# A change to a kernel

A Trainium2 kernel in raw Bass. Each change is traced through the code before it is run; then its result is given, and at the end why.

## The inputs

From the reference program:

~~~python
D_MODEL = 2048
BATCH = 1
SEQ = 256
DEPTH = 1
MIX_WIDTH = D_MODEL
DIFF_WIDTH = MIX_WIDTH // 2
MLA_WIDTH = MIX_WIDTH - DIFF_WIDTH
DIFF_HEAD_DIM = 64
DIFF_V_DIM = 2 * DIFF_HEAD_DIM
DIFF_HEADS = DIFF_WIDTH // DIFF_V_DIM
DIFF_ROT_DIM = DIFF_HEAD_DIM // 4
ROPE_THETA = 500000.0
LAMBDA_INIT_STD = 0.1
MLA_V_DIM = 128
MLA_HEADS = MLA_WIDTH // MLA_V_DIM
MLA_NOPE_DIM = 128
MLA_ROPE_DIM = 64
MLA_ROPE_THETA = 10000.0
Q_LORA_RANK = D_MODEL // 4
KV_LORA_RANK = D_MODEL // 8
D_FF = 4 * D_MODEL
Q_BLOCK = 128
NORM_EPS = 1e-6
N_MOD = 6
DIFF_Q_COLS = DIFF_HEADS * 2 * DIFF_HEAD_DIM
DIFF_K_COLS = DIFF_HEADS * 2 * DIFF_HEAD_DIM
DIFF_V_COLS = DIFF_HEADS * DIFF_V_DIM
IN_COLS = DIFF_Q_COLS + DIFF_K_COLS + DIFF_V_COLS + Q_LORA_RANK + KV_LORA_RANK + MLA_ROPE_DIM
HEAD_DIM = 128
MOBA_HEADS = 8
MOBA_BLOCK = 256
MOBA_TOPK = 3
DSA_HEADS = 8
IDX_HEADS = 16
IDX_DIM = 64
DSA_TOPK_MAX = 256
D_FF_2 = 4 * D_MODEL
ROPE_THETA_2 = 10000.0
Q_CHUNK = 32
RMS_EPS = 1e-6
def setup_inputs(seed=0):
    out = dict(first_inputs(seed))
    for name, value in second_inputs(seed + 1).items():
        if name != "x":
            out[name + "_2"] = value
    return out
def setup_inputs(seed=0):
    import zlib
    import numpy as np
    out = dict(_drawn_inputs(seed))
    spreads = {}
    factors = {'g_norm_mix': 5.476,
     'lambda_q1': 3.966,
     'lambda_k1': 5.527,
     'lambda_q2': 8.0,
     'lambda_k2': 8.0,
     'g_diff_sub': 4.765,
     'g_q_a': 8.0,
     'g_kv_a': 6.742,
     'g_norm_ffn': 2.827,
     'g_pre_mix_2': 2.905,
     'g_post_mix_2': 16.339,
     'g_pre_ffn_2': 49.662,
     'g_post_ffn_2': 89.151}
    for name, (base, spread) in spreads.items():
        noise = np.random.default_rng([zlib.crc32(name.encode()), seed]).standard_normal(out[name].shape)
        drawn = base * np.exp(spread * noise) if base else spread * noise
        out[name] = __import__('jax').numpy.asarray(drawn.astype(out[name].dtype))
    for name, factor in factors.items():
        out[name] = (out[name] * factor).astype(out[name].dtype)
    return out
~~~

## The kernel

This version passes the check below. Parts that the changes do not touch are left out, as marked.

~~~python
from contextlib import ExitStack
import numpy as np
import concourse.bass as bass
from concourse import mybir
ALU = mybir.AluOpType
ACT = mybir.ActivationFunctionType
AX = mybir.AxisListType
F32 = mybir.dt.float32
F32R = mybir.dt.float32r
I32 = mybir.dt.int32
P = 128
D = 2048
S = 256
QT = S // P
KT = D // P
# ... lines 16 to 31 left out
NC = 512
CHUNK = CK * NC
FULL, HALF = KT // CK, KT // CK // 2
# ... lines 35 to 37 left out
ADA = 2
N_MOD = 6
# ... lines 40 to 45 left out
    first, chunk, group = {}, 0, 0
    for name, groups, chunks in phases:
        first[name] = (chunk, group)
        chunk, group = chunk + chunks, group + groups
    first["end"] = (chunk, group)
    return first
def constants():
    def turn(dim, half, width=P):
        m = np.zeros((P, P), np.float32)
        for j in range(P):
            r = j % dim
            if r < half:
                m[j + half, j] = -1.0
            elif r < 2 * half:
                m[j - half, j] = 1.0
        return m
# ... lines 62 to 94 left out
NORMS = [("mix", 16), ("qlat", 4), ("kvlat", 2), ("ffn", 16), ("final", 16), ("premix", 16), ("post", 16),
         ("preffn", 16), ("postffn", 16)]
SPLIT_NORMS = ("mix", "qlat", "kvlat", "ffn", "premix", "preffn")
def build(nc, A, out, at):
    first = plan()
# ... lines 100 to 103 left out
    w_ada = [flat("w_ada"), flat("w_ada_2")]
    tiled = {k: flat(k).rearrange("(t p) n -> p t n", p=P) for k in
             ("w_in", "w_q_b", "w_kv_b", "w_out", "w_ff1", "w_ff2", "w_in_2", "w_moba_out_2", "w_dsa_out_2", "w_o_2",
              "w_ff1_2", "w_ff2_2")}
    ctx = ExitStack()
    with ctx:
        def sb(name, shape, dt=F32):
            return ctx.enter_context(nc.sbuf_tensor(name, shape, dt))
        def sem(name):
# ... lines 113 to 118 stand in the diff
        ada_ring = [sb(f"ada_ring{i}", [P, D // ADA]) for i in range(ADA)]
        cross = sb("cross", [P, 4, S])
        consts = sb("consts_sb", [P, at["inv_d"][1]])
        vecs = sb("vecs", [P, VECS])
        mods = sb("mods", [P, 2 * N_MOD * KT])
        silu = sb("silu", [P, 3 * KT])
        cols = sb("cols", [P, 8, KT])
        small = sb("small", [P, 2, 4, 4])
        neg_lam = sb("neg_lam", [P, 1])
        gain = sb("gain", [P, 1])
        tables = sb("tables", [P, 4, S])
        wi = sb("wi", [P, QT, IDX_HEADS])
        top8 = sb("top8", [P, QT, 8])
        work = sb("work", [P, 7, 4 * S])
        with nc.sbuf_tensor("proj", [P, 56, S], F32) as proj:
            pass
        y = sb("y", [P, KT, S])
        f_acts = sb("f_acts", [P, KT, 2 * S], F32R)
        ps = ctx.enter_context(nc.psum_tensor("ps", [P, 8, 512], F32))
        def const(name):
            a, b = at[name]
            return consts[:, a:b]
        ident, ones = const("ident"), const("ones")
        q_st = work[:, 0, :].rearrange("p (j n) -> p j n", n=S)
        second_st = work[:, 1, :].rearrange("p (j n) -> p j n", n=S)
        v_st = work[:, 2, :].rearrange("p (t n) -> p t n", n=NC)
        scores = [work[:, 3 + t, :].rearrange("p (j n) -> p j n", n=S) for t in range(QT)]
        pT = work[:, 5:7, :].rearrange("p t (j n) -> p t j n", n=S)
        ada_acc = lambda a: work[:, 2 * a:2 * a + 2, :].rearrange("p a n -> p (a n)")
# ... lines 148 to 155 stand in the diff
        lam_work = work[:, 5, 768:1024]
        pos_i = cross[0:1, 0, :].bitcast(I32)
        pos_f = cross[0:1, 1, :]
        pos = work[:, 4, 0:S]
        ang = [work[:, 4, (1 + k) * S:(2 + k) * S] for k in range(3)]
        norm_tmp = proj[:, 32:48, :]
        sq_sum, sq_piece = proj[:, 48:52, :], [proj[:, 52:56, :], cross]
        start_ring = [proj[:, 16 + 8 * k:24 + 8 * k, :].rearrange("p t n -> p (t n)") for k in range(START)]
        DQ, DK, DV, QL, KL, KPE, VM, QN, QR, KN = 0, 8, 16, 24, 28, 52, 24, 32, 40, 44
        MQ, MK, MV, SQ, SK, SV, QI = 0, 8, 16, 24, 32, 40, 48
        GA, GB = 8, 32
        vtok = lambda tile: proj[:, tile:tile + 8, :].rearrange("p (t a) n -> p t (a n)", t=QT)
        xtok = lambda: proj[:, 0:16, :].rearrange("p (t a) n -> p t (a n)", t=QT)
        out_tok = proj[:, 16:32, :].rearrange("p (t a) n -> p t (a n)", t=QT)
        consts_landed, x_landed, out_stored = sem("consts_landed"), sem("x_landed"), sem("out_stored")
        raw_landed = [sem(f"raw_landed{i}") for i in range(RAW)]
        start_landed = [sem(f"start_landed{i}") for i in range(START)]
        ada_landed = [sem(f"ada_landed{i}") for i in range(ADA)]
        hi_ready, lo_ready, weights_used = sem("hi_ready"), sem("lo_ready"), sem("weights_used")
        group_out = sem("group_out")
        squared, ff_hi, gate_exp, gate_plus, gated = (sem(n) for n in ("squared", "ff_hi", "gate_exp", "gate_plus", "gated"))
        relued = sem("relued")
# ... lines 178 to 183 stand in the diff
            sem(n) for n in ("pos_ready", "pos_spread", "pos_copied", "pool_step", "angle_ready", "sin_ready"))
        x_turned, x_ready = sem("x_turned"), sem("x_ready")
        dve_link = sem("dve_link")
        sq_ready, sq_added, sum_spread, normed, n_hi, acts_ready = (
            sem(n) for n in ("sq_ready", "sq_added", "sum_spread", "normed", "n_hi", "acts_ready"))
        mean_ready, root_taken = sem("mean_ready"), sem("root_taken")
        x_updated = sem("x_updated")
        turned, rope_step, roped, staged, q_staged, scored, masked, row_max, neg_max, exp_done, inv_sum, second_scaled, probs_ready = (
            sem(n) for n in ("turned", "rope_step", "roped", "staged", "q_staged", "scored", "masked", "row_max", "neg_max", "exp_done",
                             "inv_sum", "second_scaled", "probs_ready"))
        p_turned, pT_ready, pv_done, o_stored = (sem(n) for n in ("p_turned", "pT_ready", "pv_done", "o_stored"))
        dn_sq, dn_sum, dn_diagonal, dn_spread, dn_normed, dn_hi = (
            sem(n) for n in ("dn_sq", "dn_sum", "dn_diagonal", "dn_spread", "dn_normed", "dn_hi"))
        o_hi, o_split = sem("o_hi"), sem("o_split")
        wi_turned, wi_copied, ix_scored, ix_relu, ix_summed = (
            sem(n) for n in ("wi_turned", "wi_copied", "ix_scored", "ix_relu", "ix_summed"))
        y_turned, y_copied = sem("y_turned"), sem("y_copied")
        PARTS = {first[p][0] + c: k for p, k in (("kvlat", 2), ("qb", 4), ("ki2", 2)) for c in range(FULL)}
# ... lines 202 to 206 left out
        def out_banks(g, tiles=4):
            return ps[:, 2 * (g % 2):2 * (g % 2) + 2, :].rearrange("p b (j n) -> p (b j) n", n=S)[:, 0:tiles, :]
# ... lines 209 to 212 left out
        for name, tiles in NORMS:
# ... lines 214 to 216 left out
        for name, tiles in NORMS:
# ... lines 218 to 220 left out
        for name, tiles in NORMS:
# ... lines 222 to 228 left out
        def _(sp):
            def load(dst, src):
                sp.dma_start(dst, src).then_inc(consts_landed, 16)
# ... lines 232 to 243 left out
            def start_tile(u, n, seg, row):
                if n is not None:
                    sp.wait_ge(ada_used, n)
                sp.dma_start(start_ring[u], w_ada[0][row, seg * D:(seg + 1) * D]).then_inc(start_landed[u], 16)
# ... lines 248 to 254 left out
            def chunk(n, d, *parts):
                if n >= RAW:
                    sp.wait_ge(lo_ready, n - RAW + 1 + d)
                for dst, src in parts:
                    sp.dma_start(dst, src).then_inc(raw_landed[n % RAW], 16)
# ... lines 260 to 273 left out
            groups(first["v1"][0], 0, w, 4 * NC, FULL)
# ... lines 275 to 320 left out
        def _(pool):
            step = [0]
            def segment(n0, w, seg):
                half = D // ADA
                def tile(k, d):
                    for u in range(ADA):
                        pool.wait_ge(ada_used, ADA * (k - 1) + u + 1 + d * ADA)
                        rows = slice(0, P) if isinstance(d, int) else bass.ds(d * P + (k - n0) * P, P)
                        pool.dma_start(ada_ring[u][:, :], w[rows, seg * D + u * half:seg * D + (u + 1) * half])\
                            .then_inc(ada_landed[u], 16)
# ... lines 331 to 345 left out
            for k, inv in enumerate(("inv_m", "inv_d")):
                link(nc.gpsimd.tensor_scalar(ang[0], pos, const(inv), None, ALU.mult))
                for s, lead in enumerate((0.25, 0.0)):
# ... lines 349 to 352 left out
                    src = ang[0]
                    for c in (c1, c2, c3):
                        link(nc.gpsimd.tensor_scalar(ang[2], ang[1], -c, None, ALU.mult))
                        link(nc.gpsimd.tensor_tensor(a, src, ang[2], ALU.add))
                        src = a
                    link(nc.gpsimd.tensor_scalar(a, a, lead * TWO_PI, EDGE, ALU.add, ALU.min))
                    step[0] += 1
# ... lines 360 to 366 stand in the diff
            def split_chunk(n, d=0):
                if n >= END:
                    return
                act.wait_ge(raw_landed[n % RAW], landed(n) + d * (16 // RAW))
                if n >= SPLIT:
                    act.wait_ge(weights_used, n - SPLIT + 1 + d)
                nc.scalar.activation(hi[n % SPLIT][:, :], raw[n % RAW][:, :], ACT.Copy).then_inc(hi_ready, 1)
            def group(n, g, per=FULL, d=0, dg=0, kind="plain", up=0, dup=0, tile=None, batches={}, after={}):
                for c in range(per):
                    split_chunk(n + c + SPLIT, d)
                    if c in after:
                        after[c]()
                    if c in batches:
                        index_relu(batches[c])
                if kind == "up":
                    act.wait_ge(acts_ready, split0["ffn" if up < 4 * QUARTERS else "preffn"] + 4)
                    act.wait_ge(squared, up + 1 + dup)
                    nc.scalar.activation(f_acts[:, tile, 0:S], cross[:, :, :], ACT.Copy).then_inc(ff_hi, 1)
                if kind == "gate":
                    act.wait_ge(weights_used, n + per + d)
                    act.wait_ge(group_out, g + dg)
                    nc.scalar.activation(cross[:, :, :], out_banks(g), ACT.Exp, scale=-1.0).then_inc(gate_exp, 1)
            def index_relu(b):
# ... lines 390 to 392 left out
                nc.scalar.activation([q_st, second_st][b % 2], ps[:, 6:8, :].rearrange("p b (j n) -> p (b j) n", n=S), ACT.Relu)\
                    .then_inc(ix_relu, 1)
            def square(name, q, src):
# ... lines 396 to 399 left out
                nc.scalar.activation(dst[:, 0:b - a, :], src[:, a:b, :], ACT.Square).then_inc(sq_ready, 1)
# ... lines 401 to 418 left out
            def norm_split(name, tile0=0, shift=None):
                tiles, p0 = norm_tiles[name], split0[name]
                for q in range(-(-tiles // 4)):
                    a, b = 4 * q, min(4 * q + 4, tiles)
                    act.wait_ge(normed, p0 + q + 1)
                    if shift is None:
                        nc.scalar.activation(acts[:, tile0 + a:tile0 + b, 0:S], norm_tmp[:, a:b, :], ACT.Copy).then_inc(n_hi, 1)
                    else:
                        for t in range(a, b):
                            last = nc.scalar.activation(acts[:, tile0 + t, 0:S], norm_tmp[:, t, :], ACT.Identity,
# ... lines 429 to 435 left out
            for t in range(QT):
                for q in range(4):
                    act.wait_ge(x_turned, 4 * t + q + 1)
                    nc.scalar.activation(xT[:, 4 * q:4 * q + 4, t * P:(t + 1) * P],
                                         ps[:, 4 * t + q, :].rearrange("p (j n) -> p j n", n=P), ACT.Copy).then_inc(x_ready, 1)
            act.wait_ge(x_ready, 4 * QT)
            for q in range(4):
                square("mix", q, xT)
# ... lines 444 to 463 stand in the diff
            n0, g0 = first["qb"]
            for u in range(4):
                group(n0 + 2 * u, g0 + u, 2)
            n0, g0 = first["kvb"]
            for u in range(2):
                group(n0 + 2 * u, g0 + 2 * u, 2)
            act.wait_ge(group_out, first["out1"][1])
            def attention(kind, q0, v0):
                it0, its = KINDS[kind]
                per = 2 if kind == "diff" else 4
                with act.Fori(it0 + 1, it0 + 1 + its) as step:
                    i = step - (it0 + 1)
                    act.wait_ge(group_out, first["out1" if kind in ("diff", "mla") else "gates"][1])
                    nc.scalar.activation(v_st[:, :, 0:per * P], vtok(v0)[:, :, bass.ds(i * (per * P), per * P)], ACT.Copy)\
                        .then_inc(staged, 1)
                    for t in range(QT):
                        s = ps[:, 2 * t:2 * t + 2, :].rearrange("p b (j n) -> p (b j) n", n=S)
# ... lines 481 to 487 left out
                    for t in range(QT):
                        act.wait_ge(p_turned, i * 2 + (2 * it0 + t + 1))
                        nc.scalar.activation(pT[:, :, 0:per, t * P:(t + 1) * P],
                                             ps[:, 4 + 2 * t:6 + 2 * t, :].rearrange("p k (j n) -> p k j n", n=P)[:, :, 0:per, :],
                                             ACT.Copy).then_inc(pT_ready, 1)
                    act.wait_ge(group_out, first["out1" if kind in ("diff", "mla") else "gates"][1])
                    act.wait_ge(pv_done, step)
                    nc.scalar.activation(proj[:, bass.ds(i * per + q0, per), :],
                                         ps[:, 4:4 + per // 2, :].rearrange("p b (j n) -> p (b j) n", n=S), ACT.Copy).then_inc(o_stored, 1)
            act.wait_ge(mod_ready, 4)
            attention("diff", DQ, DV)
            act.wait_ge(o_stored, 4)
            for h in range(2):
                nc.scalar.activation(work[:, h, :], proj[:, DQ + 4 * h:DQ + 4 * h + 4, :], ACT.Square).then_inc(dn_sq, 1)
            root(head_root, head_mean)
            for h in range(2):
                act.wait_ge(dn_normed, h + 1)
                nc.scalar.activation(acts[:, 4 * h:4 * h + 4, 0:S], work[:, 4 + h, :].rearrange("p (j n) -> p j n", n=S), ACT.Copy).then_inc(dn_hi, 1)
            act.wait_ge(o_split, 1)
            attention("mla", QN, VM)
            def split_o(tile, src, m):
                act.wait_ge(o_stored, m)
                for h in range(0, 8, 4):
                    nc.scalar.activation(acts[:, tile + h:tile + h + 4, 0:S], src[:, h:h + 4, :], ACT.Copy).then_inc(o_hi, 1)
# ... lines 512 to 514 left out
            act.wait_ge(mod_ready, 5)
# ... lines 516 to 537 left out
            act.wait_ge(mod_ready, 8)
# ... lines 539 to 551 left out
            act.wait_ge(mod_ready, 10)
# ... lines 553 to 561 left out
            for q in range(4):
                nc.scalar.activation(acts[:, 4 * q:4 * q + 4, 0:S], proj[:, GA + 4 * q:GA + 4 * q + 4, :], ACT.Copy).then_inc(o_hi, 1)
# ... lines 564 to 569 left out
            act.wait_ge(mod_ready, 11)
# ... lines 571 to 573 left out
            for q in range(4):
                for t in range(QT):
                    act.wait_ge(y_turned, QT * q + t + 1)
                    nc.scalar.activation(out_tok[:, t, q * 512:(q + 1) * 512], ps[:, 4 * t + q, :], ACT.Copy).then_inc(y_copied, 1)
        @block.vector
        def _(dve):
# ... lines 580 to 584 left out
                dve.wait_ge(dve_link, links[0])
            def split_chunk(n, d=0):
                if n >= END:
                    return
                dve.wait_ge(hi_ready, n + 1 + d)
                V.tensor_tensor(lo[n % SPLIT][:, :], raw[n % RAW][:, :], hi[n % SPLIT][:, :].bitcast(F32), ALU.subtract)\
                    .then_inc(lo_ready, 1)
            def ada(u, n, place, d=0, dcol=None):
# ... lines 593 to 609 stand in the diff
                                ps[:, 7, :].rearrange("p (c j n) -> p n j c", c=4, j=4)[:, 0],
                                vecs[:, b:b + KT].rearrange("p (j c) -> p j c", c=4), ALU.add).then_inc(mod_ready, 1)
            def finish(seg):
                dve.wait_ge(seg_reduced, seg + 1)
                b = VEC["b_ada"] + seg * KT
                V.tensor_tensor(mods[:, seg * KT:(seg + 1) * KT], ps[:, 5 + seg % 3, 0:KT], vecs[:, b:b + KT], ALU.add).then_inc(mod_ready, 1)
            def group(n, g, per=FULL, d=0, dg=0, tiles=4, adas=(), out=None, middle=None, batches={}):
                halves = ADA * len(adas)
                for c in range(per):
                    split_chunk(n + c + SPLIT, d)
                    for h in range(c * halves // per, (c + 1) * halves // per):
                        ada(h % ADA, *adas[h // ADA])
                    if middle is not None and c == MIDDLE + 1:
                        middle()
                    if c - 1 in batches:
                        index_sum(batches[c - 1])
                dve.wait_ge(weights_used, n + per + d)
                out(out_banks(g, tiles))
            def plain(dst):
                def run(left):
                    V.tensor_copy(dst, left).then_inc(group_out, 1)
                return run
            def values(dst):
                def run(left):
                    V.tensor_copy(dst, left.rearrange("p (t j) n -> p t (j n)", t=QT)).then_inc(group_out, 1)
                return run
            def residual(tiles, gate):
                def run(left):
                    for j, tile in enumerate(tiles):
# ... lines 639 to 672 left out
            def loop(phase, pairs, out, per=FULL, n_ada=0, m0=0, place=0):
                n0, g0 = first[phase]
                with dve.Fori(0, pairs) as i:
                    for u in range(2):
                        adas = [(m0 + u * n_ada + k, place, i * (2 * n_ada), i * (2 * n_ada)) for k in range(n_ada)]
# ... lines 678 to 703 left out
            def norm_split(name, src, scale, shift, tile0=0):
                tiles, p0 = norm_tiles[name], split0[name]
# ... lines 706 to 730 left out
            cos_m, sin_m, cos_d, sin_d = (tables[:, k, :] for k in range(4))
            cos128, sin128, cos64, sin64 = (const(n) for n in ("cos128", "sin128", "cos64", "sin64"))
            ropes = [0]
            def rope(x, cos, sin):
                k, n = ropes[0], x.shape[1]
                ropes[0] += 1
                rot = ps[:, 4:6, :].rearrange("p b (j n) -> p (b j) n", n=S)[:, 0:n, :]
                dve.wait_ge(turned, k + 1)
                V.tensor_tensor(cross[:, 0:n, :], rot, spread(sin, n), ALU.mult).then_inc(rope_step, 1)
                V.tensor_tensor(x, x, spread(cos, n), ALU.mult).then_inc(rope_step, 1)
                dve.wait_ge(rope_step, 2 * k + 2)
                V.tensor_tensor(x, x, cross[:, 0:n, :], ALU.add).then_inc(roped, 1)
                dve.wait_ge(roped, k + 1)
# ... lines 744 to 746 left out
            V.tensor_copy(vecs[:, :], ps[:, 0, 0:VECS]).then_inc(vecs_ready, 1)
# ... lines 748 to 756 left out
            V.tensor_copy(silu_wide[:, :, :], silu[:, 0:KT].unsqueeze(2).to_broadcast([P, KT, 32])).then_inc(wide_ready, 1)
# ... lines 758 to 761 left out
            V.tensor_copy(pos, ps[:, 1, 0:S]).then_inc(pos_copied, 1)
            dve.wait_ge(lam_spread, 1)
            V.tensor_copy(neg_lam[:, :], ps[:, 2, 0:1]).then_inc(lam_ready, 1)
            for q in range(4):
                add_squares("mix", q)
            root("mix")
            finish_row(0)
# ... lines 769 to 797 stand in the diff
                def q_heads(left, u=u):
                    V.tensor_copy(proj[:, QN + 2 * u:QN + 2 * u + 2, :], left[:, 0:2, :])
# ... lines 800 to 806 stand in the diff
                    rope(proj[:, QR:QR + 4, :], cos_m, sin_m)
                group(n0 + 2 * u, g0 + 2 * u, 2, out=plain(proj[:, KN + 4 * u:KN + 4 * u + 4, :]))
                values(vtok(VM)[:, :, u * NC:(u + 1) * NC])(out_banks(g0 + 2 * u + 1))
            def attention(kind, q0, second0=None, mask=None, between=None):
                it0, its = KINDS[kind]
                per = 2 if kind == "diff" else 4
                def step(i):
                    if second0 is not None:
                        V.tensor_copy(second_st[:, 0:2, :], proj[:, bass.ds(i * 2 + second0, 2), :])
                    V.tensor_copy(q_st[:, 0:per, :], proj[:, bass.ds(i * per + q0, per), :]).then_inc(q_staged, 1)
# ... lines 817 to 819 left out
                    for t in range(QT):
                        at_t = 2 * it0 + t + 1
                        s = ps[:, 2 * t:2 * t + 2, :].rearrange("p b (j n) -> p (b j) n", n=S)
# ... lines 823 to 869 left out
            for h in range(2):
                dve.wait_ge(dn_spread, h + 1)
                V.scalar_tensor_tensor(work[:, 4 + h, :], proj[:, DQ + 4 * h:DQ + 4 * h + 4, :].rearrange("p j n -> p (j n)"), gain[:, 0:1],
                                       ps[:, 1 + 2 * h:3 + 2 * h, :].rearrange("p b n -> p (b n)"), ALU.mult, ALU.mult).then_inc(dn_normed, 1)
# ... lines 874 to 880 left out
            def split_o(tile, src, k):
                for h in range(0, src.shape[1], 4):
                    dve.wait_ge(o_hi, k + h // 4 + 1)
                    V.tensor_tensor(acts[:, tile + h:tile + h + 4, S:2 * S], src[:, h:h + 4, :],
                                    acts[:, tile + h:tile + h + 4, 0:S].bitcast(F32), ALU.subtract).then_inc(o_split, 1)
# ... lines 886 to 895 left out
            dve.wait_ge(mod_ready, 5)
# ... lines 897 to 918 left out
            with dve.Fori(0, QUARTERS - 1) as q:
                def tiles(k0):
# ... lines 921 to 936 left out
            dve.wait_ge(mod_ready, 6)
# ... lines 938 to 949 left out
            dve.wait_ge(mod_ready, 8)
# ... lines 951 to 966 left out
            def rotated_groups(phase, phase_v, q0, v0, m0, start=None, batches=lambda g: {}):
                n0, g0 = first[phase]
                for g in range(4):
                    group(n0 + FULL * g, g0 + g, out=plain(proj[:, q0 + 4 * g:q0 + 4 * g + 4, :]), adas=[(m0 + g, 2)], batches=batches(g),
                          middle=(lambda: rope(proj[:, q0 + 4 * g - 4:q0 + 4 * g, :], cos128, sin128)) if g else start)
                n0, g0 = first[phase_v]
                for u in range(2):
                    group(n0 + FULL * u, g0 + u, out=values(vtok(v0)[:, :, u * NC:(u + 1) * NC]), batches=batches(4 + u),
                          adas=[(m0 + 4 + 2 * u + k, 2) for k in range(2)],
                          middle=None if u else lambda: rope(proj[:, q0 + 12:q0 + 16, :], cos128, sin128))
# ... lines 977 to 979 left out
            for u in range(2):
                group(n0 + FULL * u, g0 + u, out=plain(proj[:, QI + 4 * u:QI + 4 * u + 4, :]),
                      middle=(lambda: rope(proj[:, QI:QI + 4, :], cos64, sin64)) if u else None)
# ... lines 983 to 987 left out
            def start_index():
                rope(tables[:, 3:4, :], cos64, sin64)
                dve.wait_ge(wi_turned, 1)
                V.tensor_copy(wi[:, :, :], ps[:, 6, 0:QT * IDX_HEADS].rearrange("p (t h) -> p t h", t=QT)).then_inc(wi_copied, 1)
# ... lines 992 to 997 left out
            dve.wait_ge(mod_ready, 10)
# ... lines 999 to 1033 left out
            def post(name, g, seg, k, after=lambda q: None):
                link(V.tensor_tensor(cols[:, k, :], mods[:, seg * KT:(seg + 1) * KT], vecs[:, VEC[g]:VEC[g] + KT], ALU.mult))
                root(name)
                for q in range(4):
# ... lines 1038 to 1042 left out
                    after(q)
            post("post", "g_post_mix_2", 8, 3, lambda q: add_squares("preffn", q - 1) if q > 0 else None)
            total("preffn", 3)
            finish(10)
            dve.wait_ge(mod_ready, 11)
# ... lines 1048 to 1052 left out
            clear(11, 0, 11)
# ... lines 1054 to 1059 left out
            finish(11)
            dve.wait_ge(mod_ready, 12)
            post("postffn", "g_post_ffn_2", 11, 5)
        @block.tensor
        def _(pe):
            M = nc.tensor.matmul
            def free(g, dg=0):
                if g >= 2:
                    pe.wait_ge(group_out, g - 1 + dg)
            def product(h, l, right, out, start, stop):
# ... lines 1070 to 1076 stand in the diff
                    slot = (n + c) % SPLIT
                    if fresh and CK * c in fresh:
                        pe.wait_ge(*fresh[CK * c])
                    pe.wait_ge(lo_ready, n + c + 1 + d)
                    h = hi[slot][:, 0:CK * width].rearrange("p (t n) -> p t n", n=width)
                    l = lo[slot][:, 0:CK * width].rearrange("p (t n) -> p t n", n=width)
                    for t in range(CK):
                        k = CK * c + t
                        for j, at in enumerate(places):
                            js = slice(j * P, min((j + 1) * P, width))
                            last = product(h[:, t, js], l[:, t, js], src[:, tile0 + k, :], out[0:js.stop - js.start, at, :],
                                           k == 0 and at % 2 == 0, k == CK * per - 1 and (at % 2 == 1 or at + 1 not in places))
                    last.then_inc(weights_used, 1)
                    if middle is not None and c == MIDDLE:
# ... lines 1091 to 1096 stand in the diff
                for t in range(QT):
                    xh, xl = acts[:, k, t * P:(t + 1) * P], acts[:, k, S + t * P:S + (t + 1) * P]
                    M(out(t), xh, hw, start=start, stop=False)
# ... lines 1100 to 1106 stand in the diff
                    pe.wait_ge(lo_ready, n + c + 1)
                    h = hi[slot][:, :].rearrange("p (t n) -> p t n", n=NC)
                    l = lo[slot][:, :].rearrange("p (t n) -> p t n", n=NC)
                    for t in range(CK):
                        k = CK * c + t
                        last = value_product(lambda q: ps[:, 2 * (g % 2) + q, :], k, h[:, t, :], l[:, t, :], k == 0, k == KT - 1)
                    last.then_inc(weights_used, 1)
                    if middle is not None and c == MIDDLE:
# ... lines 1115 to 1120 stand in the diff
                    for u in range(2):
                        group(n0 + u * per, g0 + u, per, i * (2 * per), i * 2, tile0=tile0, fresh=fresh if u == 0 else None)
            turns = [0]
            def turn(matrix, x, g):
                k, n = turns[0], x.shape[1]
                turns[0] += 1
                if k > 0:
                    pe.wait_ge(roped, k)
                pe.wait_ge(group_out, g + 1)
                for b in range(0, n, 2):
                    m = min(2, n - b)
                    last = M(ps[:, 4 + b // 2, 0:m * S], const(matrix), x[:, b:b + m, :], start=True, stop=True)
                last.then_inc(turned, 1)
            def reduce_segment(seg, acc):
                pe.wait_ge(ada_used, ADA * KT * (seg + 1))
                if seg >= 3:
                    pe.wait_ge(mod_ready, seg - 2)
                for t in range(KT):
                    last = M(ps[:, 5 + seg % 3, t:t + 1], ada_acc(acc)[:, t * P:(t + 1) * P], ones[:, 0:1], start=True, stop=True)
                last.then_inc(seg_reduced, 1)
            def spread_sum(name):
                tiles = norm_tiles[name]
                if tiles > 4:
                    pe.wait_ge(sq_added, adds0[name] + tiles // 4 - 1)
                else:
                    pe.wait_ge(sq_ready, piece0[name] + 1)
                tiles = min(tiles, 4)
                for j in range(tiles):
                    last = M(ps[:, 4, 0:S], ones, sq_sum[:, j, :], start=j == 0, stop=j == tiles - 1)
                last.then_inc(sum_spread, 1)
            pe.wait_ge(consts_landed, N_CONSTS)
            n = 0
            for k, rows in enumerate(VEC_ROWS):
                m = sum(r for _, r in rows)
                last = nc.tensor.transpose(ps[:, 0, n:n + m], vec_rows[0:m, k, :], ident[0:m, 0:m])
# ... lines 1156 to 1158 left out
            M(ps[:, 1, 0:S], ones[0:1, :], pos_f, start=True, stop=True).then_inc(pos_spread, 1)
            pe.wait_ge(lam_row, 1)
            M(ps[:, 2, 0:1], ones[0:1, :], lam_work[0:1, 133:134], start=True, stop=True).then_inc(lam_spread, 1)
# ... lines 1162 to 1165 left out
            for t in range(QT):
                for q in range(4):
                    for j in range(4):
                        last = nc.tensor.transpose(ps[:, 4 * t + q, j * P:(j + 1) * P], xtok()[:, t, (4 * q + j) * P:(4 * q + j + 1) * P], ident)
# ... lines 1170 to 1172 left out
            for s in range(2):
                for k in range(KT):
                    n = KT * s + k
                    pe.wait_ge(start_landed[n % START], 16 * (n // START + 1))
                    for j in range(4):
                        last = M(ps[32 * j:32 * j + 32, 5 + s, :], silu_wide[:, k, :], start_ring[n % START][:, j * NC:(j + 1) * NC],
                                 start=k == 0, stop=k == KT - 1)
# ... lines 1180 to 1208 stand in the diff
            for u in range(2):
                if u == 1:
                    pe.wait_ge(mod_ready, 4)
                    turn("turn64", proj[:, QR:QR + 4, :], g0 - 1)
                pe.wait_ge(group_out, g0 + 2 * u)
                for e in range(2):
                    slot = (n0 + 2 * u + e) % SPLIT
# ... lines 1216 to 1218 left out
                    for j in range(2):
                        for t in range(2):
                            product(h[:, t, j, 0, :], l[:, t, j, 0, :], acts[:, 4 + t, :], out_banks(g0 + 2 * u)[:, 2 * e + j, :], t == 0, t == 1)
                    for t in range(2):
                        last = value_product(lambda q: ps[:, 2 * ((g0 + 1) % 2) + q, e * S:(e + 1) * S].rearrange("p (h n) -> p h n", n=P),
# ... lines 1224 to 1226 left out
            def attention(kind, q0, k0):
                it0, its = KINDS[kind]
                per = 2 if kind == "diff" else 4
                with pe.Fori(0, its) as i:
                    pe.wait_ge(q_staged, i + (it0 + 1))
                    for t in range(QT):
                        for j in range(4):
                            o = ps[:, 2 * t + j % 2, (j // 2) * S:(j // 2 + 1) * S]
                            qs = slice(t * P, (t + 1) * P)
                            if kind == "diff":
                                r = slice(DIFF_DH * (j % 2), DIFF_DH * (j % 2 + 1))
                                last = M(o, q_st[r, j // 2, qs], second_st[r, j // 2, :], start=True, stop=True)
# ... lines 1239 to 1275 left out
            def quarter(n0, g0, dq, fresh=None, last=False):
# ... lines 1277 to 1279 left out
                with pe.Fori(0, 2) as i:
                    for u in range(2):
                        group(n0 + (4 + u) * FULL, g0 + 4 + u, FULL, dq * (8 * FULL) + i * (2 * FULL), dq * 8 + i * 2, src=f_acts,
                              fresh={KT - 4: (group_out, dq * 8 + (g0 + 4))} if u == 0 else None)
# ... lines 1284 to 1309 left out
            def rotated_groups(phase, phase_v, q0, fresh=None, start=None, batches=lambda g: {}):
                n0, g0 = first[phase]
                for g in range(4):
                    group(n0 + FULL * g, g0 + g, fresh=fresh if g == 0 else None, batches=batches(g),
                          middle=(lambda: turn("turn128", proj[:, q0 + 4 * g - 4:q0 + 4 * g, :], g0 + g - 1)) if g else start)
# ... lines 1315 to 1333 left out
            pe.wait_ge(mod_ready, 10)
# ... lines 1335 to 1372 left out
~~~

## The check

Each version is built for the chip and then run in the instruction-level simulator with its race detector on. The run must end, and the outputs must be finite and agree with the reference within bounds. A version can fail by a data race, a semaphore race, a deadlock, NaN or inf, wrong values, a read of memory that it has not written, or a refusal by the build. The simulator fills memory that was never written with NaN and refuses most reads of bytes that still belong to an earlier tile.

## Change 1, to the kernel above

~~~diff
--- before.py
+++ after.py
@@ -113,6 +113,7 @@
             return ctx.enter_context(nc.semaphore(name))
         xT = sb("xT", [P, KT, S])
         acts = sb("acts", [P, KT, 2 * S], F32R)
+        sb("weights_shift", [P, 16])
         raw = [sb(f"raw{i}", [P, CHUNK]) for i in range(RAW)]
         hi = [sb(f"hi{i}", [P, CHUNK], F32R) for i in range(SPLIT)]
         lo = [sb(f"lo{i}", [P, CHUNK], F32R) for i in range(SPLIT)]
@@ -148,8 +149,9 @@
         rstd = work[:, 6, 0:S]
         rstd2 = work[:, 6, S:2 * S]
         root_tmp = work[:, 6, 2 * S:3 * S]
-        silu_wide = work[:, 0, 0:32 * KT].rearrange("p (k n) -> p k n", n=32)
-        mod_rows = work[:, 1, :].rearrange("p (s n) -> p s n", n=NC)
+        silu_wide = work[:, 2, 0:32 * KT].rearrange("p (k n) -> p k n", n=32)
+        mod_rows = work[:, 3, :].rearrange("p (s n) -> p s n", n=NC)
+        pair_tiles = [[ada_ring[0][:, :], ada_ring[1][:, :]], [work[:, 0, :], work[:, 1, :]]]
         head_root, head_mean, head_tmp = (work[:, 6, k * HEADS * QT:(k + 1) * HEADS * QT] for k in range(3))
         vec_rows = work[:, 5, 0:512].rearrange("p (k n) -> p k n", n=P)
         lam_rows = work[:, 5, 512:768]
@@ -178,6 +180,7 @@
         y_summed = sem("y_summed")
         ada_used, acc_cleared, seg_reduced, mod_ready = (sem(n) for n in ("ada_used", "acc_cleared", "seg_reduced", "mod_ready"))
         wide_ready, rows_copied = sem("wide_ready"), sem("rows_copied")
+        pair_landed = [sem(f"pair_landed{i}") for i in range(2)]
         vecs_turned, vecs_ready, silu_exp = (sem(n) for n in ("vecs_turned", "vecs_ready", "silu_exp"))
         lam_exp_in, lam_exp, lam_row, lam_spread, lam_ready = (sem(n) for n in ("lam_exp_in", "lam_exp", "lam_row", "lam_spread", "lam_ready"))
         pos_ready, pos_spread, pos_copied, pool_step, angle_ready, sin_ready = (
@@ -360,7 +363,14 @@
                     nc.gpsimd.tensor_scalar(a, a, -EDGE, None, ALU.max).then_inc(pool_step, 1)
                     pool.wait_ge(pool_step, step[0])
             nc.gpsimd.memset(ang[2], 0.0).then_inc(angle_ready, 1)
-            for s in range(2, 2 * N_MOD):
+            half = D // ADA
+            for p in range(2 * KT):
+                pool.wait_ge(ada_used, ADA * (2 * KT + p - 1 if p >= 2 else 2 * KT - 4))
+                seg, k = 2 + p // KT, p % KT
+                for u in range(2):
+                    pool.dma_start(pair_tiles[p % 2][u], w_ada[0][k * P:(k + 1) * P, seg * D + u * half:seg * D + (u + 1) * half])\
+                        .then_inc(pair_landed[p % 2], 16)
+            for s in range(4, 2 * N_MOD):
                 segment(KT * s, w_ada[s // N_MOD], s % N_MOD)
         @block.scalar
         def _(act):
@@ -444,20 +454,28 @@
             act.wait_ge(angle_ready, 1)
             nc.scalar.activation(tables[:, :, :], tables[:, :, :], ACT.Sin).then_inc(sin_ready, 1)
             norm_root()
+            def copy_rows(seg):
+                act.wait_ge(ada_used, ADA * KT * (seg + 1))
+                if seg == 2:
+                    act.wait_ge(seg_reduced, 2)
+                nc.scalar.activation(mod_rows[:, seg % 2, :], ps[:, min(5 + seg, 6), :], ACT.Copy).then_inc(rows_copied, 1)
+            copy_rows(0)
             for n in range(SPLIT):
                 split_chunk(n)
+            copy_rows(1)
             act.wait_ge(mod_ready, 2)
             norm_split("mix", shift=0)
             for phase, groups in (("qk1", 4), ("v1", 2), ("qlat", 1)):
                 n0, g0 = first[phase]
                 for u in range(groups):
-                    group(n0 + FULL * u, g0 + u)
+                    group(n0 + FULL * u, g0 + u, after={0: lambda: copy_rows(2)} if (phase, u) == ("v1", 0) else {})
             def query_latent():
                 act.wait_ge(group_out, first["kvlat"][1])
                 square("qlat", 0, proj[:, QL:QL + 4, :])
             group(*first["kvlat"], after={2: query_latent, MIDDLE + 1: norm_root})
             act.wait_ge(group_out, first["qb"][1])
             norm_split("qlat")
+            copy_rows(3)
             square("kvlat", 0, proj[:, KL:KL + 2, :])
             norm_root()
             norm_split("kvlat", 4)
@@ -593,17 +611,15 @@
                 col = n % KT + KT * (n // KT >= N_MOD)
                 col = silu[:, bass.ds((d if dcol is None else dcol) + col, 1)]
                 part = work[:, bass.ds(place + u, 1), :]
-                dve.wait_ge(ada_landed[u], 16 * (n - 2 * KT + 1) + d * 16)
+                dve.wait_ge(ada_landed[u], 16 * (n - 4 * KT + 1) + d * 16)
                 dve.wait_ge(ada_used, ADA * (n - 1) + u + 1 + d * ADA)
                 V.scalar_tensor_tensor(part, ada_ring[u][:, :].unsqueeze(1), col, part, ALU.mult, ALU.add).then_inc(ada_used, 1)
             def clear(k, acc, reduced=0):
                 if reduced:
                     dve.wait_ge(seg_reduced, reduced)
                 V.memset(ada_acc(acc), 0.0).then_inc(acc_cleared, 1)
-                dve.wait_ge(acc_cleared, k - 1)
+                dve.wait_ge(acc_cleared, k - 3)
             def finish_row(seg):
-                dve.wait_ge(ada_used, ADA * KT * (seg + 1))
-                V.tensor_copy(mod_rows[:, seg, :], ps[:, 5 + seg, :]).then_inc(rows_copied, 1)
                 dve.wait_ge(seg_reduced, seg + 1)
                 b = VEC["b_ada"] + seg * KT
                 V.tensor_tensor(mods[:, seg * KT:(seg + 1) * KT].rearrange("p (j c) -> p j c", c=4),
@@ -769,29 +785,25 @@
             for n in range(SPLIT):
                 split_chunk(n)
             finish_row(1)
-            clear(2, 0)
             dve.wait_ge(mod_ready, 2)
             norm_split("mix", xT, scale_cols(0, "g_norm_mix", 1), lambda t: mod(0, t))
-            clear(3, 1)
             dve.wait_ge(sin_ready, 1)
             for g in range(4):
-                group(FULL * g, g, adas=[(2 * KT + 4 * g + k, 0, 0) for k in range(4)], out=plain(proj[:, DQ + 4 * g:DQ + 4 * g + 4, :]),
+                group(FULL * g, g, out=plain(proj[:, DQ + 4 * g:DQ + 4 * g + 4, :]),
                       middle=g and (lambda: rope(proj[:, DQ + 4 * g - 4:DQ + 4 * g, :], cos_d, sin_d)) or None)
             n0, g0 = first["v1"]
-            m = 3 * KT
             for u in range(2):
-                group(n0 + FULL * u, g0 + u, adas=[(m + 4 * u + k, 2, 0) for k in range(4)], out=values(vtok(DV)[:, :, u * NC:(u + 1) * NC]),
-                      middle=None if u else lambda: rope(proj[:, DK + 4:DK + 8, :], cos_d, sin_d))
-            group(*first["qlat"], adas=[(m + 8 + k, 2, 0) for k in range(4)], out=plain(proj[:, QL:QL + 4, :]))
+                group(n0 + FULL * u, g0 + u, out=values(vtok(DV)[:, :, u * NC:(u + 1) * NC]),
+                      middle=(lambda: finish_row(2)) if u else lambda: rope(proj[:, DK + 4:DK + 8, :], cos_d, sin_d))
+            group(*first["qlat"], out=plain(proj[:, QL:QL + 4, :]))
             def kv_latent(left):
                 V.tensor_copy(proj[:, KL:KL + 2, :], left[:, 0:2, :])
                 V.tensor_copy(proj[:, KPE, :], left[:, 2, :]).then_inc(group_out, 1)
-            group(*first["kvlat"], adas=[(m + 12 + k, 2, 0) for k in range(4)], tiles=3, out=kv_latent,
+            group(*first["kvlat"], tiles=3, out=kv_latent,
                   middle=lambda: root("qlat"))
             norm_split("qlat", proj[:, QL:QL + 4, :], lambda t: vec("g_q_a", t), None)
             root("kvlat")
             norm_split("kvlat", proj[:, KL:KL + 2, :], lambda t: vec("g_kv_a", t), None, 4)
-            finish(2)
             dve.wait_ge(acts_ready, split0["kvlat"] + 1)
             n0, g0 = first["qb"]
             for u in range(4):
@@ -800,7 +812,7 @@
                     V.tensor_copy(proj[:, QR + u, :], left[:, 2, :]).then_inc(group_out, 1)
                 group(n0 + 2 * u, g0 + u, 2, tiles=3, out=q_heads)
             n0, g0 = first["kvb"]
-            finish(3)
+            finish_row(3)
             rope(proj[:, KPE:KPE + 1, :], cos_m, sin_m)
             for u in range(2):
                 if u == 1:
@@ -1070,7 +1082,8 @@
                 M(out, h, right[:, 0:S], start=start, stop=False)
                 M(out, h, right[:, S:2 * S], start=False, stop=False)
                 return M(out, l, right[:, 0:S], start=False, stop=stop)
-            def group(n, g, per=FULL, d=0, dg=0, src=acts, tile0=0, width=NC, places=(0, 1, 2, 3), fresh=None, middle=None, batches={}):
+            def group(n, g, per=FULL, d=0, dg=0, src=acts, tile0=0, width=NC, places=(0, 1, 2, 3), fresh=None, middle=None, batches={},
+                      pairs=False):
                 free(g, dg)
                 out = out_banks(g)
                 for c in range(per):
@@ -1091,6 +1104,8 @@
                         middle()
                     if c in batches:
                         index_batch(batches[c])
+                    if pairs and c % 2:
+                        pair((n + c) // 2)
             def normed_pieces(name):
                 return {4 * q: (acts_ready, split0[name] + q + 1) for q in range(4)}
             def value_product(out, k, hw, lw, start, stop):
@@ -1100,7 +1115,7 @@
                     M(out(t), xh, lw, start=False, stop=False)
                     last = M(out(t), xl, hw, start=False, stop=stop)
                 return last
-            def value_group(n, g, middle=None, batches={}):
+            def value_group(n, g, middle=None, batches={}, pairs=False):
                 free(g)
                 for c in range(FULL):
                     slot = (n + c) % SPLIT
@@ -1115,6 +1130,8 @@
                         middle()
                     if c in batches:
                         index_batch(batches[c])
+                    if pairs and c % 2:
+                        pair((n + c) // 2)
             def loop(phase, pairs, per=FULL, tile0=0, fresh=None):
                 n0, g0 = first[phase]
                 with pe.Fori(0, pairs) as i:
@@ -1180,29 +1197,40 @@
                     last.then_inc(ada_used, ADA)
                 if s == 0:
                     spread_sum("mix")
-            for s in range(2):
-                pe.wait_ge(rows_copied, s + 1)
-                if s == 1:
-                    pe.wait_ge(mod_ready, 1)
+            def turn_rows(seg):
+                pe.wait_ge(rows_copied, seg + 1)
+                if seg:
+                    pe.wait_ge(mod_ready, seg)
                 for c in range(4):
-                    last = nc.tensor.transpose(ps[:, 7, c * P:(c + 1) * P], mod_rows[:, s, c * P:(c + 1) * P], ident)
+                    last = nc.tensor.transpose(ps[:, 7, c * P:(c + 1) * P], mod_rows[:, seg % 2, c * P:(c + 1) * P], ident)
                 last.then_inc(seg_reduced, 1)
+            def pair(p):
+                seg, k = 2 + p // KT, p % KT
+                pe.wait_ge(pair_landed[p % 2], 32 * (p // 2 + 1))
+                if k == 0:
+                    pe.wait_ge(rows_copied, seg - 1)
+                for j in range(4):
+                    last = M(ps[32 * j:32 * j + 32, 6, :], silu_wide[:, k, :],
+                             pair_tiles[p % 2][j // 2][:, (j % 2) * NC:(j % 2 + 1) * NC], start=k == 0, stop=k == KT - 1)
+                last.then_inc(ada_used, ADA)
+            turn_rows(0)
+            turn_rows(1)
             for g in range(4):
-                group(FULL * g, g, fresh=normed_pieces("mix") if g == 0 else None,
+                group(FULL * g, g, pairs=True, fresh=normed_pieces("mix") if g == 0 else None,
                       middle=g and (lambda: turn("turn_diff", proj[:, DQ + 4 * g - 4:DQ + 4 * g, :], g - 1)) or None)
             n0, g0 = first["v1"]
             for u in range(2):
-                value_group(n0 + FULL * u, g0 + u, None if u else lambda: turn("turn_diff", proj[:, DK + 4:DK + 8, :], g0 - 1))
-            reduce_segment(2, 0)
-            group(*first["qlat"])
+                value_group(n0 + FULL * u, g0 + u, (lambda: turn_rows(2)) if u else lambda: turn("turn_diff", proj[:, DK + 4:DK + 8, :], g0 - 1),
+                            pairs=True)
+            group(*first["qlat"], pairs=True)
             n0, g0 = first["kvlat"]
-            group(n0, g0, width=384, places=(0, 1, 2), middle=lambda: spread_sum("qlat"))
+            group(n0, g0, width=384, places=(0, 1, 2), middle=lambda: spread_sum("qlat"), pairs=True)
             pe.wait_ge(normed, split0["qlat"] + 1)
             spread_sum("kvlat")
             n0, g0 = first["qb"]
             for u in range(4):
                 group(n0 + 2 * u, g0 + u, 2, width=384, places=(0, 1, 2), fresh={0: (acts_ready, split0["qlat"] + 1)} if u == 0 else None)
-            reduce_segment(3, 1)
+            turn_rows(3)
             n0, g0 = first["kvb"]
             pe.wait_ge(acts_ready, split0["kvlat"] + 1)
             turn("turn64", proj[:, KPE:KPE + 1, :], first["qb"][1] - 1)
~~~

### Trace

1. Hunks in order.
- A 64-byte tensor `weights_shift` is added, with no reader or writer printed.
- `silu_wide` moves from `work[:, 0]` to `work[:, 2]`, and `mod_rows` from `work[:, 1]` to `work[:, 3]`. `pair_tiles` names both `ada_ring` tiles, then `work[:, 0]` and `work[:, 1]`.
- Semaphores `pair_landed[0..1]` are added.
- Pool issues 2*KT = 32 pair loads, then `segment` from s = 4.
- ACT gets `copy_rows`, which reads bank 5 for segment 0 and bank 6 for segments 1 to 3.
- DVE rebases `ada_landed` to 4*KT and `acc_cleared` to k - 3. It loses the copy in `finish_row`, two clears, and the `adas` of segments 2 and 3.
- PE gets `pairs=` hooks, `turn_rows` (bank 7) and `pair` (bank 6). `reduce_segment(2, 0)` and `reduce_segment(3, 1)` go.

2. `weights_shift` adds 64 bytes per partition. The total cannot be formed, because RAW and SPLIT are left out. It has no accesses, so it can only shift addresses by a multiple of 64 bytes.

3. Moved views. `silu_wide` takes 32*16 = 512 of 1024 columns of `work[:, 2]`. `mod_rows` takes 2*512 = 1024 columns of `work[:, 3]`. Position and angle rows sit in `work[:, 4]`, the lambda rows in `work[:, 5]` and `rstd` in `work[:, 6]`, so they are disjoint. The one printed writer of `silu_wide` is `V.tensor_copy(silu_wide[:, :, :], ...).then_inc(wide_ready, 1)`. The start-up matmuls already read it under that name, ahead of `pair` on PE. The accumulators once zeroed over `work[:, 0:4]` at this time are gone with `clear(2, 0)` and `clear(3, 1)`.

4. Pair numbering. 32 pairs over the eight groups of qk1, v1, qlat and kvlat need one pair every two chunks with FULL = 8. CHUNK = CK*NC and KT = 16 fit that with CK = 2. With `pair((n + c) // 2)`, qk1 chunks 0 to 31 give p = 0..15, v1 chunks 32 to 47 give 16..23, qlat 24..27 and kvlat 28..31. Thus segment 2 is exactly qk1, and segment 3 begins at p = 16 after chunk 33, which is c = 1 of the first v1 group. The plan lines are left out, but contiguous phases in this order match the printed starts.

5. Pool loads. For p = 2, the wait is `ADA * (2 * KT + p - 1)` = 66, which is the end of pair 0, the earlier user of tile 0. For p = 16 it is 94: 64 + 2*15, the end of pair 14. For p = 31 it is 124, the end of pair 29. `pair` waits on `32 * (p // 2 + 1)`: 32 for p = 0, 288 for p = 16 and 512 for p = 31. Each parity has two 16-count loads per turn, and the next load of that parity starts only after the previous pair ended. So a full count means all bytes landed, as the Trainium skill (DMA: Bandwidth & Descriptors) requires.

6. Handover to segment 4. At n = 64, `ada_landed` must reach 16*(64 - 64 + 1) = 16, the first load. Ring 0 is refilled after `ada_used` 127, which the values 126 and then 128 make the end of pair 31. This closes for the ring. Where the first remaining clear of `work[:, 0:2]` stands is left out. With k = 4 its wait becomes `acc_cleared >= 1`, which its own memset meets.

7. PSUM bank 6 at pair 0. Each `pair` writes `ps[32*j:32*j+32, 6, :]` for four quadrants, with `start=k == 0`. Groups use banks 0 to 3, turns 4 and 5, `spread_sum` 4 and `turn_rows` 7, so no printed matmul in this stretch breaks into the accumulation. Does pair 0 overwrite segment 1's rows before ACT has copied them? Its own wait is `rows_copied >= seg - 1` = 1, which only says that segment 0 was copied. However, `turn_rows(1)` stands earlier on PE and waits `rows_copied >= 2`, so here the order exists by another line.

8. PSUM bank 6 at pair 16. Now seg = 3 and k = 0, so the wait is `pe.wait_ge(rows_copied, 2)`. That value was already reached at `turn_rows(1)`, so the wait holds nothing. The copy of segment 2 is the third increment, and the next printed PE wait for 3 is `turn_rows(2)`, the middle of the second v1 group. Is there another edge from the copy to pair 16?

9. ACT side. `after={0: lambda: copy_rows(2)}` runs at c = 0 of the first v1 group, after `split_chunk(32 + SPLIT)`. The split waits `weights_used >= 33`, the end of chunk 32 on PE. The copy waits `ada_used >= 96` (pair 15 ended) and `seg_reduced >= 2`, then reads `ps[:, 6, :]`. It can therefore start only after chunk 32, while PE is free to run chunk 33.

10. PE side before pair 16. Chunk 33 waits `lo_ready >= 34`. DVE makes that from `hi_ready` of chunk 33, which ACT issued no later than `split_chunk(32 + SPLIT)` for any SPLIT of at least 1, so ahead of the copy in program order. `free(4)` waits `group_out >= 3`, from DVE. `pair_landed[0] >= 288` hangs on `ada_used` 94, before the copy. None carries the copy's completion. Nothing orders the ACT read of bank 6 with the four matmuls of pair 16 that write it with `start=True`. The PSUM page of the Trainium skill says two engines on one bank and quadrant at once raise a collision, and that the hardware does not arbitrate. If PE gets there first, segment 2's rows are also replaced.

11. Remaining places. `copy_rows(2)` rewrites `mod_rows[:, 0]` after `seg_reduced >= 2`, hence after both first turns read; `copy_rows(3)` rewrites row 1 under the same earlier wait. `copy_rows(3)` waits `ada_used >= 128`, and pair 31 precedes PE's wait for qlat's norm, so no cycle appears. `turn_rows(2)` waits `mod_ready >= 2` and `turn_rows(3)` waits 3, each given by a `finish_row` earlier on DVE. The ACT copy of a PSUM bank to SBUF and the fp32 matmul operands are legal.

12. Weighing. The builder has no visible ground for refusal, and the semaphore counts run through without a printed cycle. The fault is the wait before pair 16: it asks for 2 where segment 2's copy gives 3. The missing order exists on every schedule, so the race detector should report bank 6, between ACT's `copy_rows(2)` and PE's pair 16, before any output is compared. Wrong modulation values would be a later consequence.

Verdict before the run: it fails with a data race (chance of passing: 4 in 100).

### Result

The version failed with a data race.

~~~text
PsumBankConflict: PSUM bank conflict (core 0): Activation READ(ps) and the earlier PE WRITE(ps) both use PSUM bank 6, partitions 0-31, and nothing orders them: the earlier instruction is PE instruction #1041 and engine Activation is only synchronized with PE instructions through #1028.
Prior Instruction I-9606 :  PE Matmult wait:S[rows_copied]>=2 out=[dt.float32@ps_set+3072:[[4096, 32], [1, 512]]] in=[dt.float32@ada_ring0_set:[[1024, 128], [1, 512]], dt.float32@work_set+2048:[[7168, 128], [1, 32]]] start_tensor_calc=True stop_tensor_calc=False tile_size=(128, 32) tile_position=(0, 0) 
Current Instruction I-2624 : ACT Activation wait:S[seg_reduced]>=2 out=[dt.float32@work_set+3072:[[7168, 128], [1, 512]]] in=[dt.float32@ps_set+3072:[[4096, 128], [1, 512]], 0, 1, 0] func=ActivationFunctionType.Copy  update:S[rows_copied]++1
~~~

## Trying a fix

Steps 8 to 10 found it: PE's printed `wait:S[rows_copied]>=2`, on the matmul from `ada_ring0` into bank 6, is pair 16's; the ACT read is `copy_rows(2)`, whose increment makes 3. PE #1041 needs 3 there, so `seg - 1` should be `seg`.

~~~diff
--- before.py
+++ after.py
@@ -1209,5 +1209,5 @@
                 pe.wait_ge(pair_landed[p % 2], 32 * (p // 2 + 1))
                 if k == 0:
-                    pe.wait_ge(rows_copied, seg - 1)
+                    pe.wait_ge(rows_copied, seg)
                 for j in range(4):
                     last = M(ps[32 * j:32 * j + 32, 6, :], silu_wide[:, k, :],
~~~

Pair 16 now waits for the third copy; pair 0 waits for 2, already met at `turn_rows(1)`. No cycle appears: `copy_rows(2)` needs `ada_used` 96, `seg_reduced` 2 and chunk 32's `weights_used`, all given before pair 16 on PE. No count or space changes. The remaining risk is a second fault around the handover to segment 4, where the clears are left out; `finish_row(3)` likely orders those after pair 31. Chance of passing: 86 in 100.

The patched version passed the check.

The run confirms that this one wait closes the reported fault and that no second one stood behind it in the simulator; the patched version was not run on a chip. The patch cures the fault: the wait counts the copy whose read must end first. It gives up only the freedom to start pair 16 before that copy ends, and no part of the change. The forecast marks as likely what rests on the clears left out.

## Why change 1 failed

The deciding rule is the PSUM page's of the Trainium skill: two engines on one bank and quadrant need a semaphore between them. Before the change segments 2 and 3 were summed by DVE in `work`, and `reduce_segment` put them in banks 7 and 5, so no later segment's matmul met segment 2's rows in bank 6.

A chip would be exposed too: the page says the hardware does not arbitrate, and a collision gives an error and wrong read data.

The trace in hindsight. The forecast before the run was right, and for the reported cause. Steps 8 to 10 decided it, and they hold: step 8 found that the wait "holds nothing", and step 10 found no other edge from the copy to pair 16. Recounted: 66, 94 and 124 for Pool's waits, 288 and 512 for `pair_landed`, and p = 16 after chunk 33 all agree with the code. Step 4 rested on the unprinted plan, step 6 left the first remaining clear open, and step 2 could not form the space total. The failing run settles that the version built and ran as far as pair 16; the patched version's pass covers the rest under the simulator.

To carry over. When an accumulation bank is reused segment after segment, check that each segment's first `start=True` matmul is ordered, by its own wait or by an earlier one, after the copy-out of the segment just before it. Test the second handover, since another wait (here `turn_rows(1)`) can hide a count that is one too low at the first.
